# A change to a kernel

A Trainium2 kernel in raw Bass. Each change is traced through the code before it is run; then its result is given, and at the end why.

## The inputs

From the reference program:

~~~python
D_MODEL = 2048
BATCH = 1
SEQ = 512
DEPTH = 1
CHUNK = 64
N_BRANCH = 4
BRANCH_W = D_MODEL // 4
GMLP_BLOCK = 128
GMLP_GROUPS = 4
GMLP_GW = BRANCH_W // GMLP_GROUPS
HEAD_DIM = 64
N_Q_HEADS = BRANCH_W // HEAD_DIM
N_KV_HEADS = 2
Q_PER_KV = N_Q_HEADS // N_KV_HEADS
WINDOW = 128
WIN_CHUNKS = WINDOW // CHUNK
POOL_WINDOWS = (2, 4, 8, 16)
POOL_GROUPS = 4
POOL_GW = BRANCH_W // POOL_GROUPS
POOL_OUT_GW = D_MODEL // POOL_GROUPS
CONV_W = 31
D_FF = -(-8 * D_MODEL // (3 * 256)) * 256
IN_A = 2 * BRANCH_W
IN_B_Q = N_Q_HEADS * HEAD_DIM
IN_B_KV = N_KV_HEADS * HEAD_DIM
IN_B = IN_B_Q + 2 * IN_B_KV
IN_C = BRANCH_W
IN_D = 2 * BRANCH_W
D_IN = IN_A + IN_B + IN_C + IN_D
NEG = float(np.finfo(np.float32).min)
kernel_name = "hybrid_gated_parallel_mixers_chunk_causal"
_drawn_inputs = setup_inputs
def setup_inputs(seed: int = 0) -> dict:
    key = jax.random.key(seed)
    ks = jax.random.split(key, 32)
    L, D = DEPTH, D_MODEL
    def nrm(k, shape, scale):
        return jax.random.normal(k, shape, jnp.float32) * scale
    def gain(k, shape):
        return 1.0 + nrm(k, shape, 0.05)
    return {
        "x": nrm(ks[0], (BATCH, SEQ, D), 1.0),
        "norm_mix_pre": gain(ks[1], (L, D)),
        "norm_mix_post": gain(ks[2], (L, D)),
        "norm_ffn_pre": gain(ks[3], (L, D)),
        "norm_ffn_post": gain(ks[4], (L, D)),
        "w_in": nrm(ks[5], (L, D, D_IN), D ** -0.5),
        "a_vnorm_g": gain(ks[6], (L, BRANCH_W)),
        "a_vnorm_b": nrm(ks[7], (L, BRANCH_W), 0.02),
        "a_w_s": nrm(ks[8], (L, GMLP_GROUPS, GMLP_BLOCK, GMLP_BLOCK), GMLP_BLOCK ** -0.5),
        "a_b_s": gain(ks[9], (L, GMLP_GROUPS, GMLP_BLOCK)),
        "a_w_out": nrm(ks[10], (L, BRANCH_W, D), BRANCH_W ** -0.5),
        "b_sinks": nrm(ks[11], (L, N_Q_HEADS), 0.5),
        "b_w_out": nrm(ks[12], (L, BRANCH_W, D), BRANCH_W ** -0.5),
        "c_w_map": nrm(ks[13], (L, POOL_GROUPS, POOL_GW, POOL_OUT_GW), POOL_GW ** -0.5),
        "c_scale": gain(ks[14], (L, D)),
        "d_w_dw": nrm(ks[15], (L, CONV_W, BRANCH_W), CONV_W ** -0.5),
        "d_b_dw": nrm(ks[16], (L, BRANCH_W), 0.02),
        "d_ln_g": gain(ks[17], (L, BRANCH_W)),
        "d_ln_b": nrm(ks[18], (L, BRANCH_W), 0.02),
        "d_w_out": nrm(ks[19], (L, BRANCH_W, D), BRANCH_W ** -0.5),
        "w_gate": nrm(ks[20], (L, N_BRANCH, D, D), D ** -0.5),
        "b_gate": nrm(ks[21], (L, N_BRANCH, D), 0.02),
        "w_o": nrm(ks[22], (L, D, D), D ** -0.5),
        "w_ffn_in": nrm(ks[23], (L, D, 2 * D_FF), D ** -0.5),
        "w_ffn_out": nrm(ks[24], (L, D_FF, D), D_FF ** -0.5),
    }
def setup_inputs(seed=0):
    import zlib
    import numpy as np
    out = dict(_drawn_inputs(seed))
    spreads = {}
    factors = {'a_vnorm_g': 3.343,
     'a_vnorm_b': 8.0,
     'a_b_s': 3.03,
     'b_sinks': 8.0,
     'd_b_dw': 3.766,
     'd_ln_g': 2.732,
     'd_ln_b': 8.0,
     'b_gate': 8.0}
    for name, (base, spread) in spreads.items():
        noise = np.random.default_rng([zlib.crc32(name.encode()), seed]).standard_normal(out[name].shape)
        drawn = base * np.exp(spread * noise) if base else spread * noise
        out[name] = __import__('jax').numpy.asarray(drawn.astype(out[name].dtype))
    for name, factor in factors.items():
        out[name] = (out[name] * factor).astype(out[name].dtype)
    return out
~~~

## The kernel

This version passes the check below. Parts that the changes do not touch are left out, as marked.

~~~python
from contextlib import ExitStack
import numpy as np
import concourse.bass as bass
from concourse import mybir
F32 = mybir.dt.float32
F16 = mybir.dt.float16
I32 = mybir.dt.int32
ALU = mybir.AluOpType
ACT = mybir.ActivationFunctionType
AX = mybir.AxisListType
P = 128
D = 2048
S = 512
KT = D // P
BW = 512
BT = BW // P
NB = S // P
DFF = 5632
FT = DFF // P
HD = 64
CONV_W = 31
POOL_WINDOWS = (2, 4, 8, 16)
CHUNK = 64
RMS_EPS, LN_EPS = 1e-6, 1e-5
MASKED = -1e30
POOL_BLOCKS = 2
FFN_TURNS = 10
WSCALE = 256.0
UNSCALE = 1.0 / WSCALE
CW = KT * 2 * P
BRW = (3 * BT + 1) * 2 * P
OK = 11
OC = FT // OK
OW = OK * 2 * P
N_IN = 13
PAIRS = KT // 2
C_D, C_B, C_AV, C_AU, C_C = 0, 4, 7, 9, 11
C_G = N_IN
C_O = C_G + 5 * PAIRS
C_F = C_O + PAIRS
C_X = C_F + FT
C_END = C_X + OC * PAIRS
E_G = N_IN
E_O = E_G + 4 * PAIRS
E_F = E_O + PAIRS
E_X = E_F + FT
V_PRE, V_POST, V_FPRE, V_FPOST, V_CS = 0, KT, 2 * KT, 3 * KT, 4 * KT
V_BG = 5 * KT
V_DW = V_BG + 4 * KT
V_DB = V_DW + CONV_W * BT
V_LG = V_DB + BT
V_LB = V_LG + BT
NV = V_LB + BT
R_VG, R_VB, R_BS, R_SK = 0, BW, 2 * BW, 3 * BW
NR = 3 * BW + 8
HALF0, HALF1 = slice(0, 64), slice(64, 128)
class Count:
    def __init__(self):
        self.n, self.turn, self.per_turn = 0, None, 0
    def up(self):
        self.n += 1
        return self.now()
    def now(self):
        return self.n if self.turn is None else self.turn * self.per_turn + self.n
    def enter(self, turn, per_turn):
        self.turn, self.per_turn, self.start = turn, per_turn, self.n
    def leave(self, turns):
        assert self.n - self.start == self.per_turn, (self.n, self.start)
        self.n, self.turn = self.start + self.per_turn * turns, None
def at(base, per_turn=0, turn=None):
    return base if turn is None else turn * per_turn + base
def block_program(nc, x, w_in, w_gate, w_branch, w_o, w_ffn_in, w_ffn_out, vecs_d, rows_d, ws_d,
                  out, x2_spill):
    with ExitStack() as ctx:
        def sb(name, shape, dt):
            return ctx.enter_context(nc.sbuf_tensor(name, shape, dt))
        def sem(name):
            return ctx.enter_context(nc.semaphore(name))
# ... lines 79 to 83 left out
        work = sb("work", [P, 4, S], F32)
        vecs = sb("vecs", [P, NV], F32)
        rows = sb("rows", [P, NR], F32)
        wst = sb("wst", [P, BT, P], F32)
        ident = sb("ident", [P, P], F32)
        ones = sb("ones", [P, P], F32)
        mask = sb("mask", [P, 2 * P], F32)
        rinv = sb("rinv", [P, S], F32)
        std = sb("std", [P, S], F32)
        lnstat = sb("lnstat", [P, NB, 6], F32)
        lnmv = sb("lnmv", [P, NB, 2], F32)
        lnrs = sb("lnrs", [P, NB], F32)
        smax = sb("smax", [P, 4, 4], F32)
        poolfix = sb("poolfix", [P, 4, 16], F32)
        posi = sb("posi", [P, 16], I32)
        warm = sb("warm", [P, 1], F32)
        def view(region, start, n, dt, pattern=None, **sizes):
            v = region[:, start:start + n]
            if dt != F32:
                v = v.bitcast(dt)
            return v.rearrange(pattern, **sizes) if pattern else v
# ... lines 105 to 126 left out
        a_u = view(region_b, 3 * b2, b2, F32, "p (k s) -> p k s", k=BT)
        merged = view(region_b, 0, K2, F16, "p (k l s) -> p k l s", k=KT, l=2)
        h2 = merged
        ffn = x_in
        x2_back = stage[:, :, :].rearrange("p u (k s) -> p (u k) s", s=S)
        psum = ctx.enter_context(nc.psum_tensor("psum", [P, 8, S], F32))
        x_landed = [sem(f"x_landed{i}") for i in range(4)]
        vecs_landed, rows_landed, ws_landed = sem("vecs_landed"), sem("rows_landed"), sem("ws_landed")
        w_landed = [sem(f"w_landed{i}") for i in range(2)]
        res_landed = [sem(f"res_landed{i}") for i in range(2)]
        x2_spilled, x2_landed = sem("x2_spilled"), [sem(f"x2_landed{i}") for i in range(2)]
        out_stored = sem("out_stored")
        consts_ready, ident_zero, ident_ready, posi_ready = (
            sem("consts_ready"), sem("ident_zero"), sem("ident_ready"), sem("posi_ready"))
        cs_ready, wst_masked = sem("cs_ready"), sem("wst_masked")
        hi_ready, lo_ready = sem("hi_ready"), sem("lo_ready")
        tile0_done = sem("tile0_done")
        chunk_done = sem("chunk_done")
        evicted0, evicted1 = sem("evicted0"), sem("evicted1")
        sq_ready, sq_used = sem("sq_ready"), sem("sq_used")
        sum_ready, std_ready, rinv_ready = sem("sum_ready"), sem("std_ready"), sem("rinv_ready")
        xr_ready, h_hi, h_lo = sem("xr_ready"), sem("h_hi"), sem("h_lo")
        piece_hi, piece_lo = sem("piece_hi"), sem("piece_lo")
        sq_folded, mix_scaled = sem("sq_folded"), sem("mix_scaled")
        glu_ready = sem("glu_ready")
        conv_done, mean_done, centered, csq_ready, var_done, cstd_ready, cnorm_ready, silu_ready, d_hi, d_lo = (
            sem(n) for n in ("conv_done", "mean_done", "centered", "csq_ready", "var_done",
# ... lines 154 to 165 left out
        osq_ready, osq_used, osum_ready = sem("osq_ready"), sem("osq_used"), sem("osum_ready")
        x2_ready, x2sq_used, f_silu, f_ready, f_hi, f_lo, y_out, y_scaled, y_pool = (
            sem(n) for n in ("x2_ready", "x2sq_used", "f_silu", "f_ready", "f_hi", "f_lo", "y_out", "y_scaled", "y_pool"))
        act_step, dve_step, pool_step = sem("act_step"), sem("dve_step"), sem("pool_step")
        block = ctx.enter_context(nc.Block())
        @block.sync
        def _(sp):
            def load(n0, src, width=CW, per_turn=0, turn=None):
                if n0 >= 2:
                    sp.wait_ge(lo_ready, at(n0 - 1, per_turn, turn))
                sp.dma_start(stage[:, n0 % 2, 0:width], src).then_inc(w_landed[n0 % 2], 16)
            def pair_stage(n0, jj, per_turn=0, turn=None):
                j = at(jj, 2, turn)
                for b in range(4):
                    src = w_gate[jj, b] if turn is None else \
                        w_gate[bass.ds(j, 1), b].rearrange("o p n -> (o p) n")
                    load(n0 + b, src, CW, per_turn, turn)
                src = w_branch[jj] if turn is None else \
                    w_branch[bass.ds(j, 1)].rearrange("o p n -> (o p) n")
                load(n0 + 4, src, BRW, per_turn, turn)
            def one(w, i):
                return w[bass.ds(i, 1)].rearrange("o p n -> (o p) n")
# ... lines 188 to 224 left out
            def store(b):
                sp.dma_start(out[:, 2 * b:2 * b + 2, :], x2_back[:, 2 * b:2 * b + 2, :]).then_inc(out_stored, 16)
# ... lines 227 to 235 left out
        def _(pool):
# ... lines 237 to 250 left out
            pool.wait_ge(ws_landed, 16)
            pool.wait_ge(ident_ready, 1)
            pool.wait_ge(posi_ready, 1)
            nc.gpsimd.memset(wst[HALF1, :, 0:CHUNK], 0.0).then_inc(wst_masked, 1)
            pool.wait_ge(wst_masked, 1)
            for i in range(BT):
                pool.wait_ge(evicted1, i + 1)
                nc.gpsimd.tensor_tensor(glu[:, i, :], work[:, 2 * (i % 2), :], work[:, 2 * (i % 2) + 1, :],
                                        ALU.mult).then_inc(glu_ready, 1)
            pool.wait_ge(evicted1, C_C + 2)
            for g in range(BT):
                if g >= 2:
                    pool.wait_ge(win_used, g - 1)
                src = c_x[:, g, :]
                for k in range(g + 1):
                    d = 1 << k
                    dst = work[:, 2 * (g % 2) + (g - k) % 2, :]
                    nc.gpsimd.tensor_copy(dst[:, 0:d], src[:, 0:d]).then_inc(pool_step, 1)
                    step.up()
                    last = nc.gpsimd.tensor_tensor(dst[:, d:S], src[:, d:S], src[:, 0:S - d], ALU.add)
                    last.then_inc(pool_step, 1)
                    pool.wait_ge(pool_step, step.up())
                    src = dst
                pool.wait_ge(posi_ready, 2)
                nc.gpsimd.tensor_tensor(src[:, 0:16], src[:, 0:16], poolfix[:, g, :], ALU.mult).then_inc(win_ready, 1)
            for phase in range(2):
                if phase == 1:
                    pool.wait_ge(rinv_ready, 2)
                    nc.gpsimd.memset(std[:, :], 0.0).then_inc(pool_step, 1)
                    pool.wait_ge(pool_step, step.up())
                    for b in range(PAIRS):
                        pool.wait_ge(sq_ready, PAIRS + b + 1)
                        nc.gpsimd.tensor_tensor(std[:, :], std[:, :], work[:, 2 * (b % 2), :], ALU.add).then_inc(pool_step, 1)
                        pool.wait_ge(pool_step, step.up())
                        nc.gpsimd.tensor_tensor(std[:, :], std[:, :], work[:, 2 * (b % 2) + 1, :], ALU.add).then_inc(x2sq_used, 1)
                        pool.wait_ge(x2sq_used, b + 1)
                if phase == 0:
                    pool.wait_ge(m_lo, KT)
                else:
                    pool.wait_ge(f_lo, 1)
                nc.gpsimd.memset(std[:, :], 0.0).then_inc(pool_step, 1)
                pool.wait_ge(pool_step, step.up())
                with pool.Fori(0, PAIRS) as turn:
                    step.enter(turn, 1)
                    for t in range(2):
                        pool.wait_ge(osq_ready, at(2 * PAIRS * phase + t + 1, 2, turn))
                        if t == 1:
                            pool.wait_ge(pool_step, step.up())
                        ins = nc.gpsimd.tensor_tensor(std[:, :], std[:, :], work[:, t, :], ALU.add)
                        ins.then_inc(pool_step if t == 0 else osq_used, 1)
                    pool.wait_ge(osq_used, at(PAIRS * phase + 1, 1, turn))
                step.leave(PAIRS)
            pool.wait_ge(rinv_ready, 4)
            pool.wait_ge(x2_landed[1], 16)
            pool.wait_ge(evicted1, E_X + PAIRS)
            for b in range(PAIRS - POOL_BLOCKS, PAIRS):
                two = slice(2 * b, 2 * b + 2)
                nc.gpsimd.tensor_tensor(ffn[:, two, :], ffn[:, two, :],
                                        rinv[:, :].unsqueeze(1).to_broadcast([P, 2, S]), ALU.mult).then_inc(pool_step, 1)
                pool.wait_ge(pool_step, step.up())
                nc.gpsimd.tensor_tensor(x2_back[:, two, :], x2_back[:, two, :], ffn[:, two, :], ALU.add).then_inc(y_pool, 1)
        @block.scalar
        def _(act):
            step = Count()
            def hi(n0, width=CW, per_turn=0, turn=None):
                act.wait_ge(w_landed[n0 % 2], at(16 * (n0 // 2 + 1), 8 * per_turn, turn))
                if n0 >= 2:
                    act.wait_ge(chunk_done, at(n0 - 1, per_turn, turn))
                nc.scalar.activation(whi[:, n0 % 2, 0:width], stage[:, n0 % 2, 0:width], ACT.Copy,
                                     scale=WSCALE).then_inc(hi_ready, 1)
            def hi_pieces(n0):
                act.wait_ge(w_landed[n0 % 2], 16 * (n0 // 2 + 1))
                if n0 >= 2:
                    act.wait_ge(chunk_done, n0 - 1)
                for i in range(4):
                    at_ = slice(i * CW // 4, (i + 1) * CW // 4)
                    nc.scalar.activation(whi[:, n0 % 2, at_], stage[:, n0 % 2, at_], ACT.Copy,
                                         scale=WSCALE).then_inc(piece_hi if i < 3 else hi_ready, 1)
            def evict0(e0, dst, func=ACT.Identity, per_turn=0, turn=None, **kw):
                act.wait_ge(tile0_done, at(e0 + 1, per_turn, turn))
                nc.scalar.activation(dst, psum[:, 0, :], func, scale=UNSCALE, **kw).then_inc(evicted0, 1)
            def evict1(n0, dst, func=ACT.Identity, per_turn=0, turn=None, **kw):
                act.wait_ge(chunk_done, at(n0 + 1, per_turn, turn))
                nc.scalar.activation(dst, psum[:, 1, :], func, scale=UNSCALE, **kw).then_inc(evicted1, 1)
            def mean_root(src, n, eps, done, value, ready):
                act.wait_ge(done, value)
                nc.scalar.activation(std[:, :], src, ACT.Sqrt, scale=1.0 / n, bias=eps).then_inc(ready, 1)
            def load_sqrt_table():
                nc.scalar.activation(warm[:, :], ones[:, 0:1], ACT.Sqrt).then_inc(act_step, 1)
            act.wait_ge(consts_ready, 1)
            load_sqrt_table()
            for b in range(PAIRS):
                if b % 2 == 0:
                    act.wait_ge(x_landed[b // 2], 16)
                if b >= 2:
                    act.wait_ge(sq_used, b - 1)
                nc.scalar.activation(work[:, 2 * (b % 2):2 * (b % 2) + 2, :], x_in[:, 2 * b:2 * b + 2, :],
                                     ACT.Square).then_inc(sq_ready, 1)
            mean_root(psum[:, 7, :], D, RMS_EPS, sum_ready, 1, std_ready)
            hi_pieces(0)
            for k in range(KT):
                act.wait_ge(xr_ready, k // 2 + 1)
                nc.scalar.activation(h[:, k, 0, :], work[:, k % 4, :], ACT.Copy,
                                     scale=vecs[:, V_PRE + k:V_PRE + k + 1]).then_inc(h_hi, 1)
            def exp_part(u):
                act.wait_ge(s_shift, u + 1)
                lo_key = 0 if u >= 2 else P
                nc.scalar.activation(prob[:, u % 2, :, lo_key:], prob[:, u % 2, :, lo_key:], ACT.Exp).then_inc(exp_ready, 1)
                nc.scalar.activation(smax[:, 1, :], smax[:, 1, :], ACT.Exp).then_inc(exp_ready, 1)
            def evict_prob_t(u):
                act.wait_ge(pt_done, u + 1)
                if u >= 2:
                    act.wait_ge(pv_done, u - 1)
                m0 = 0 if u >= 2 else 1
                nc.scalar.activation(prob_t[:, u % 2, m0:, :], psum[:, 4 + m0:6, :], ACT.Copy).then_inc(pt_ready, 1)
            def heads_high(u):
                m, g = u // 2, u % 2
                half = HALF1 if g else HALF0
                act.wait_ge(pv_done, u + 1)
                nc.scalar.activation(b_out[half, :, 0, m * P:m * P + P],
                                     psum[half, 6, :].rearrange("p (k q) -> p k q", k=4), ACT.Copy).then_inc(b_hi, 1)
            def tasks(k):
                if k == 16:
                    act.wait_ge(centered, 1)
                    nc.scalar.activation(work[:, :, :], conv[:, :, :], ACT.Square).then_inc(csq_ready, 1)
                if k == 15:
                    act.wait_ge(vt_done, 1)
# ... lines 378 to 456 left out
            def norm_pair(n0, e0, dst, gain, j0, phase, pairs_before, pairs_per_turn, per_turn, turn):
                for t in range(2):
# ... lines 459 to 462 left out
                    else:
                        act.wait_ge(chunk_done, at(n0 + 1, per_turn, turn))
                    nc.scalar.activation(work[:, t, :], psum[:, t, :], ACT.Square, scale=UNSCALE).then_inc(osq_ready, 1)
                    j = at(j0 + t, 2 * pairs_per_turn, turn)
                    d = dst[:, j, :] if turn is None else dst[:, bass.ds(j, 1), :].rearrange("p o s -> p (o s)")
                    g = vecs[:, gain + j:gain + j + 1] if turn is None else vecs[:, bass.ds(j + gain, 1)]
                    nc.scalar.activation(d, psum[:, t, :], ACT.Copy, scale=g).then_inc(evicted1 if t else evicted0, 1)
            def o_chunk(n0, e0, j0, pairs_before, turn):
                hi(n0 + 1, CW, 2, turn)
                norm_pair(n0, e0, mix, V_POST, j0, 0, pairs_before, 2, 2, turn)
            act.wait_ge(act_step, 1)
            load_sqrt_table()
            o_chunk(C_O, E_O, 0, 0, None)
            o_chunk(C_O + 1, E_O + 1, 2, 1, None)
            with act.Fori(0, PAIRS // 2 - 1) as turn:
                o_chunk(C_O + 2, E_O + 2, 4, 2, turn)
                o_chunk(C_O + 3, E_O + 3, 6, 3, turn)
            mean_root(psum[:, 7, :], D, RMS_EPS, osum_ready, 1, std_ready)
            hi_pieces(C_F + 1)
            for b in range(PAIRS):
                act.wait_ge(x2_ready, 2 * b + 2)
                for k in (2 * b, 2 * b + 1):
                    nc.scalar.activation(h2[:, k, 0, :], res[:, k, :], ACT.Copy,
                                         scale=vecs[:, V_FPRE + k:V_FPRE + k + 1]).then_inc(h_hi, 1)
                if b >= 2:
                    act.wait_ge(x2sq_used, b - 1)
                nc.scalar.activation(work[:, 2 * (b % 2):2 * (b % 2) + 2, :], res[:, 2 * b:2 * b + 2, :],
                                     ACT.Square).then_inc(sq_ready, 1)
            mean_root(psum[:, 7, :], D, RMS_EPS, sum_ready, 2, std_ready)
            hi_pieces(C_F + 2)
            def ffn_chunk(n0, j0, width, turn):
                if n0 > C_F + 1:
                    hi(n0 + 1, width, 2, turn)
                w = 2 * ((n0 - C_F) % 2)
                act.wait_ge(evicted0, at(E_F + j0 + 1, 2, turn))
                nc.scalar.activation(work[:, w, :], work[:, w, :], ACT.Silu, scale=UNSCALE).then_inc(f_silu, 1)
                act.wait_ge(f_ready, at(j0 + 1, 2, turn))
                j = at(j0, 2, turn)
                dst = f[:, j, 0, :] if turn is None else \
                    f[:, bass.ds(j, 1), 0, :].rearrange("p o s -> p (o s)")
                nc.scalar.activation(dst, work[:, w, :], ACT.Copy).then_inc(f_hi, 1)
            ffn_chunk(C_F, 0, CW, None)
            ffn_chunk(C_F + 1, 1, CW, None)
# ... lines 506 to 510 left out
            def out_pair(n0, e0, j0, pairs_before, last, turn):
                for c in range(OC):
                    if not (last and c == OC - 1):
                        hi(n0 + c + 1, OW, OC, turn)
                if pairs_before == 0:
                    act.wait_ge(f_lo, FT)
                norm_pair(n0 + OC - 1, e0, ffn, V_FPOST, j0, 1, pairs_before, 1, OC, turn)
            act.wait_ge(act_step, 2)
            load_sqrt_table()
            out_pair(C_X, E_X, 0, 0, False, None)
            with act.Fori(0, PAIRS - 2) as turn:
                out_pair(C_X + OC, E_X + 1, 2, 1, False, turn)
            out_pair(C_END - OC, E_X + PAIRS - 1, KT - 2, PAIRS - 1, True, None)
            mean_root(psum[:, 7, :], D, RMS_EPS, osum_ready, 2, std_ready)
        @block.vector
        def _(dve):
            step = Count()
            V = nc.vector
            def lo(n0, width=CW, per_turn=0, turn=None):
                dve.wait_ge(hi_ready, at(n0 + 1, per_turn, turn))
                V.scalar_tensor_tensor(out=wlo[:, n0 % 2, 0:width], in0=stage[:, n0 % 2, 0:width], scalar=WSCALE,
                                       in1=whi[:, n0 % 2, 0:width], op0=ALU.mult, op1=ALU.subtract).then_inc(lo_ready, 1)
            def lo_piece(n0, i, done):
                at_ = slice(i * CW // 4, (i + 1) * CW // 4)
                if i < 3:
                    dve.wait_ge(piece_hi, done + i + 1)
                else:
                    dve.wait_ge(hi_ready, n0 + 1)
                V.scalar_tensor_tensor(out=wlo[:, n0 % 2, at_], in0=stage[:, n0 % 2, at_], scalar=WSCALE,
                                       in1=whi[:, n0 % 2, at_], op0=ALU.mult, op1=ALU.subtract).then_inc(piece_lo if i < 3 else lo_ready, 1)
            def inverse_root(value):
                dve.wait_ge(std_ready, value)
                V.reciprocal(rinv[:, :], std[:, :]).then_inc(rinv_ready, 1)
                dve.wait_ge(rinv_ready, value)
            dve.wait_ge(vecs_landed, 16)
            for v0, v1 in ((V_POST, V_FPRE), (V_FPOST, V_BG)):
                V.tensor_scalar(vecs[:, v0:v1], vecs[:, v0:v1], UNSCALE, None, ALU.mult).then_inc(cs_ready, 1)
            dve.wait_ge(posi_ready, 1)
            for g, w in enumerate(POOL_WINDOWS):
# ... lines 550 to 552 left out
            dve.wait_ge(dve_step, step.now())
            V.reciprocal(poolfix[:, :, :], poolfix[:, :, :]).then_inc(dve_step, 1)
            dve.wait_ge(dve_step, step.up())
            for g, w in enumerate(POOL_WINDOWS):
# ... lines 557 to 560 left out
            for b in range(PAIRS):
                dve.wait_ge(sq_ready, b + 1)
                w = 2 * (b % 2)
                V.tensor_tensor(work[:, w, :], work[:, w, :], work[:, w + 1, :], ALU.add).then_inc(sq_folded, 1)
            def scaled(b):
                if b >= 2:
                    dve.wait_ge(h_lo, 2 * (b - 1))
                V.tensor_tensor(work[:, 2 * (b % 2):2 * (b % 2) + 2, :], x_in[:, 2 * b:2 * b + 2, :],
                                rinv[:, :].unsqueeze(1).to_broadcast([P, 2, S]), ALU.mult).then_inc(xr_ready, 1)
            inverse_root(1)
            scaled(0)
            for b in range(PAIRS):
                if b % 2 == 0:
                    lo_piece(0, b // 2, 0)
                if b + 1 < PAIRS:
                    scaled(b + 1)
                dve.wait_ge(xr_ready, b + 1)
                for k in (2 * b, 2 * b + 1):
                    dve.wait_ge(h_hi, k + 1)
                    V.scalar_tensor_tensor(out=h[:, k, 1, :], in0=work[:, k % 4, :],
                                           scalar=vecs[:, V_PRE + k:V_PRE + k + 1], in1=h[:, k, 0, :],
                                           op0=ALU.mult, op1=ALU.subtract).then_inc(h_lo, 1)
            def softmax(u):
                m = u // 2
# ... lines 585 to 592 left out
                V.scalar_tensor_tensor(out=pu, in0=bank, scalar=float(HD) ** -0.5,
                                       in1=mask[:, k0:].unsqueeze(1).to_broadcast([P, 4, keys]),
                                       op0=ALU.mult, op1=ALU.add).then_inc(s_used, 1)
                dve.wait_ge(s_used, u + 1)
                V.tensor_reduce(smax[:, 0, :], pu, AX.X, ALU.max).then_inc(dve_step, 1)
# ... lines 598 to 616 left out
            def heads_low(u):
                m = u // 2
                half = HALF1 if u % 2 else HALF0
                dve.wait_ge(b_hi, u + 1)
                V.tensor_tensor(b_out[half, :, 1, m * P:m * P + P],
                                psum[half, 6, :].rearrange("p (k q) -> p k q", k=4),
                                b_out[half, :, 0, m * P:m * P + P], ALU.subtract).then_inc(b_lo, 1)
# ... lines 624 to 640 left out
            def value_stats(m):
                dve.wait_ge(av_done, m + 1)
                V.bn_stats(lnstat[:, m, :], psum[:, 7, :]).then_inc(dve_step, 1)
                dve.wait_ge(dve_step, step.up())
                V.bn_aggr(lnmv[:, m, :], lnstat[:, m, :]).then_inc(lnvar_ready, 1)
                dve.wait_ge(lnvar_ready, m + 1)
                V.tensor_scalar(a_vn[:, m, :], psum[:, 7, :], lnmv[:, m, 0:1], None, ALU.subtract).then_inc(av_used, 1)
# ... lines 648 to 744 left out
            def pair_stage(n0, jj, task=None, per_turn=0, turn=None):
                for b in range(4):
                    if task:
                        tasks(2 * (n0 + b))
                    lo(n0 + b + 1, BRW if b == 3 else CW, per_turn, turn)
                    if task:
                        tasks(2 * (n0 + b) + 1)
                merge(n0, jj, CW, per_turn, turn)
# ... lines 753 to 765 left out
            dve.wait_ge(cs_ready, 2)
            def add_mix(b):
                if b % 4 == 0:
                    dve.wait_ge(res_landed[b // 4], 16)
                two = slice(2 * b, 2 * b + 2)
                V.tensor_tensor(mix[:, two, :], mix[:, two, :],
                                rinv[:, :].unsqueeze(1).to_broadcast([P, 2, S]), ALU.mult).then_inc(mix_scaled, 1)
                dve.wait_ge(mix_scaled, b + 1)
                V.tensor_tensor(res[:, two, :], res[:, two, :], mix[:, two, :], ALU.add).then_inc(x2_ready, 2)
            add_mix(0)
            for b in range(PAIRS):
                if b % 2 == 0:
                    lo_piece(C_F + 1, b // 2, 6)
# ... lines 779 to 781 left out
                for k in (2 * b, 2 * b + 1):
                    dve.wait_ge(h_hi, KT + k + 1)
                    V.scalar_tensor_tensor(out=h2[:, k, 1, :], in0=res[:, k, :],
                                           scalar=vecs[:, V_FPRE + k:V_FPRE + k + 1], in1=h2[:, k, 0, :],
                                           op0=ALU.mult, op1=ALU.subtract).then_inc(h_lo, 1)
            inverse_root(3)
            def ffn_chunk(n0, j0, width, turn):
                if n0 > C_F + 1:
                    lo(n0 + 1, width, 2, turn)
                w = 2 * ((n0 - C_F) % 2)
                bank = 2 if n0 == C_F + 1 else 0
                if j0 >= 2:
                    dve.wait_ge(f_lo, at(j0 - 1, 2, turn))
                if n0 > C_F + 1:
                    dve.wait_ge(tile0_done, at(E_F + j0 + 1, 2, turn))
                else:
                    dve.wait_ge(chunk_done, n0 + 1)
                V.tensor_tensor(work[:, w, :], psum[:, bank, :], rinv[:, :], ALU.mult).then_inc(evicted0, 1)
                if n0 > C_F + 1:
                    dve.wait_ge(chunk_done, at(n0 + 1, 2, turn))
                V.scalar_tensor_tensor(out=work[:, w + 1, :], in0=psum[:, bank + 1, :], scalar=UNSCALE, in1=rinv[:, :],
                                       op0=ALU.mult, op1=ALU.mult).then_inc(evicted1, 1)
                if n0 == C_F:
                    for i in range(4):
                        lo_piece(C_F + 2, i, 9)
                dve.wait_ge(evicted1, at(E_F + j0 + 1, 2, turn))
                dve.wait_ge(f_silu, at(j0 + 1, 2, turn))
                V.tensor_tensor(work[:, w, :], work[:, w, :], work[:, w + 1, :], ALU.mult).then_inc(f_ready, 1)
                if n0 == C_F:
                    dve.wait_ge(x2_spilled, 64)
                dve.wait_ge(f_ready, at(j0 + 1, 2, turn))
                dve.wait_ge(f_hi, at(j0 + 1, 2, turn))
                j = at(j0, 2, turn)
                fj = f[:, j] if turn is None else f[:, bass.ds(j, 1)].rearrange("p o l s -> p (o l) s")
                V.tensor_tensor(fj[:, 1, :], work[:, w, :], fj[:, 0, :], ALU.subtract).then_inc(f_lo, 1)
            ffn_chunk(C_F, 0, CW, None)
            ffn_chunk(C_F + 1, 1, CW, None)
# ... lines 819 to 828 left out
            inverse_root(4)
            for b in range(PAIRS - POOL_BLOCKS):
                if b % 4 == 0:
                    dve.wait_ge(x2_landed[b // 4], 16)
                two = slice(2 * b, 2 * b + 2)
                V.tensor_tensor(ffn[:, two, :], ffn[:, two, :],
                                rinv[:, :].unsqueeze(1).to_broadcast([P, 2, S]), ALU.mult).then_inc(y_scaled, 1)
                dve.wait_ge(y_scaled, b + 1)
                V.tensor_tensor(x2_back[:, two, :], x2_back[:, two, :], ffn[:, two, :], ALU.add).then_inc(y_out, 1)
        @block.tensor
        def _(pe):
            mm = nc.tensor.matmul
            def three(bank, w_at, slot, hk, start, stop):
                high = whi[:, slot, w_at:w_at + P]
                mm(psum[:, bank, :], high, hk[0], start=start, stop=False)
                mm(psum[:, bank, :], high, hk[1], start=False, stop=False)
                return mm(psum[:, bank, :], wlo[:, slot, w_at:w_at + P], hk[0], start=False, stop=stop)
            def gemm(n0, e0, src, per_turn=0, turn=None, e_per_turn=0, kts=KT, k_from=0,
                     start=True, stop=True, middle=None, ready=None):
                slot = n0 % 2
                if n0 not in (1, C_F + 2):
                    pe.wait_ge(lo_ready, at(n0 + 1, per_turn, turn))
                for t in range(2):
                    if start and e0 >= 1:
                        pe.wait_ge(evicted1 if t else evicted0, at(e0, e_per_turn, turn))
                    for k in range(kts):
                        if ready and t == 0:
                            ready(k)
                        hk = (src[:, k_from + k, 0, :], src[:, k_from + k, 1, :])
                        last = three(t, (2 * k + t) * P, slot, hk, start and k == 0, stop and k == kts - 1)
                    if t == 0:
                        if stop:
                            last.then_inc(tile0_done, 1)
                        if middle:
                            middle()
                    else:
                        last.then_inc(chunk_done, 1)
            def first_chunk():
                for k in range(KT):
                    if k == 3 * KT // 4:
                        pe.wait_ge(lo_ready, 1)
                    elif k % 4 == 0:
                        pe.wait_ge(piece_lo, k // 4 + 1)
                    pe.wait_ge(h_lo, k + 1)
                    for t in range(2):
                        last = three(t, (2 * k + t) * P, 0, (h[:, k, 0, :], h[:, k, 1, :]), k == 0, k == KT - 1)
                        if k == KT - 1:
                            last.then_inc(chunk_done if t else tile0_done, 1)
            def first_ffn_chunks():
                pe.wait_ge(lo_ready, C_F + 1)
                pe.wait_ge(evicted0, E_F)
                pe.wait_ge(evicted1, E_F)
                chunks = (C_F, C_F + 1)
                for k, n in ([(k, n) for k in range(FFN_TURNS) for n in chunks] +
                             [(k, n) for n in chunks for k in range(FFN_TURNS, KT)]):
                    if n == C_F:
                        pe.wait_ge(h_lo, KT + k + 1)
                    elif k == 3 * KT // 4:
                        pe.wait_ge(lo_ready, C_F + 2)
                    elif k % 4 == 0:
                        pe.wait_ge(piece_lo, 6 + k // 4 + 1)
                    for t in range(2):
                        last = three(2 * (n - C_F) + t, (2 * k + t) * P, n % 2, (h2[:, k, 0, :], h2[:, k, 1, :]),
                                     k == 0, k == KT - 1)
                        if k == KT - 1:
                            last.then_inc(chunk_done if t else tile0_done, 1)
                    if k == KT - 1 and n == C_F:
                        pe.wait_ge(x2sq_used, PAIRS)
                        mm(psum[:, 7, :], ones[:, :], std[:, :], start=True, stop=True).then_inc(sum_ready, 1)
            def scores(u):
                m, g = u // 2, u % 2
                half = HALF1 if g else HALF0
                k0 = 0 if m else P
                if u >= 1:
                    pe.wait_ge(s_used, u)
                for p in range(4):
                    last = mm(psum[:, 2 + p // 2, (p % 2) * 2 * P + k0:(p % 2) * 2 * P + 2 * P],
                              query[half, p, m * P:m * P + P], key[half, (m - 1) * P + k0:m * P + P], start=True, stop=True)
                last.then_inc(s_done, 1)
            def prob_transposes(u):
                m0 = 0 if u >= 2 else 1
                pe.wait_ge(prob_ready, u + 1)
                if u >= 1:
                    pe.wait_ge(pt_ready, u)
                for kb in range(m0, 2):
                    for p in range(4):
                        last = nc.tensor.transpose(psum[:, 4 + kb, p * P:p * P + P], prob[:, u % 2, p, kb * P:kb * P + P], ident[:, :])
                last.then_inc(pt_done, 1)
# ... lines 917 to 983 left out
                                      src[:, bass.ds(at(g, 1, turn), 1), l, :].rearrange("p o s -> p (o s)") for l in range(2)]
                            else:
                                hk = (src[:, k, 0, :], src[:, k, 1, :])
                            last = three(2 + i % 6, (2 * (w0 + k) + t) * P, slot, hk, k == 0, k == kts - 1)
                        last.then_inc(y_ready if i < 7 else chunk_done, 1)
            pe.wait_ge(consts_ready, 4)
            for b in range(PAIRS):
                pe.wait_ge(sq_folded, b + 1)
                mm(psum[:, 7, :], ones[:, :], work[:, 2 * (b % 2), :], start=(b == 0),
                   stop=(b == PAIRS - 1)).then_inc(sum_ready if b == PAIRS - 1 else sq_used, 1)
            first_chunk()
            pe.wait_ge(ident_ready, 1)
            def pieces_of_chunk_1(k):
                if k == 3 * KT // 4:
                    pe.wait_ge(lo_ready, 2)
                elif k % 4 == 0:
                    pe.wait_ge(piece_lo, 3 + k // 4 + 1)
            for n in range(1, N_IN):
# ... lines 1002 to 1012 left out
            def pair_stage(n0, e0, jj, per_turn=0, turn=None):
                for b in range(4):
                    gemm(n0 + b, e0 + b, h, per_turn, turn, 8)
                branch(n0 + 4, jj, per_turn, turn)
# ... lines 1017 to 1020 left out
            def merged_ready_at(k):
                pe.wait_ge(m_lo, k + 1)
            gemm(C_O, E_O, merged, ready=merged_ready_at)
            gemm(C_O + 1, E_O + 1, merged)
            with pe.Fori(0, PAIRS // 2 - 1) as turn:
                for t in range(2):
                    gemm(C_O + 2 + t, E_O + 2 + t, merged, 2, turn, 2)
            pe.wait_ge(osq_used, PAIRS)
            mm(psum[:, 7, :], ones[:, :], std[:, :], start=True, stop=True).then_inc(osum_ready, 1)
            pe.wait_ge(std_ready, 2)
            first_ffn_chunks()
            def pieces_of_third_ffn_chunk(k):
                if k == 3 * KT // 4:
                    pe.wait_ge(lo_ready, C_F + 3)
                elif k % 4 == 0:
                    pe.wait_ge(piece_lo, 9 + k // 4 + 1)
# ... lines 1037 to 1040 left out
                    gemm(C_F + 4 + t, E_F + 4 + t, h2, 2, turn, 2)
            with pe.Fori(0, PAIRS) as turn:
                for c in range(OC):
                    pe.wait_ge(f_lo, OK * (c + 1))
                    gemm(C_X + c, E_X, f, OC, turn, 1, kts=OK, k_from=OK * c, start=(c == 0), stop=(c == OC - 1))
            pe.wait_ge(osq_used, 2 * PAIRS)
            mm(psum[:, 7, :], ones[:, :], std[:, :], start=True, stop=True).then_inc(osum_ready, 1)
def _chunks(w, order):
    k = w.shape[0] // P
    w = w[:, order].reshape(k, P, -1, 2 * P)
    return np.ascontiguousarray(w.transpose(2, 1, 0, 3)).reshape(-1, P, k * 2 * P)
def kernel(**inputs):
    from concourse import bacc
# ... lines 1054 to 1071 left out
    def by_tile(v):
        return v.reshape(-1, P).T
# ... lines 1074 to 1084 left out
    args = [nc.dram_tensor(n, v.shape, mybir.dt.from_np(v.dtype), kind="ExternalInput").ap() for n, v in arrays.items()]
    out = nc.dram_tensor("out_t", (P, KT, S), F32, kind="ExternalOutput").ap()
    x2_spill = nc.dram_tensor("x2_spill", (P, KT, S), F32).ap()
# ... lines 1088 to 1092 left out
~~~

## The check

Each version is built for the chip and then run in the instruction-level simulator with its race detector on. The run must end, and the outputs must be finite and agree with the reference within bounds. A version can fail by a data race, a semaphore race, a deadlock, NaN or inf, wrong values, a read of memory that it has not written, or a refusal by the build. The simulator fills memory that was never written with NaN and refuses most reads of bytes that still belong to an earlier tile. The race detector takes semaphore waits and drains, with what follows from them, as order. Queue order serves between TensorE's matmuls and transposes, except in the row-tile case below; on another engine it does not order a compute instruction's write after an earlier compute instruction's read, whatever the distance. It also counts as data races, when nothing orders them, two engines on one PSUM bank and 32-partition quadrant, reads included; two matmuls from different row tiles of one tiling mode into one bank and quadrant; and two Pool instructions in which different Q7 cores both read or both write the same 16 partitions, the cores being counted from each operand's start partition. A wait on an engine's compute instruction covers its earlier compute instructions. Most reads of SBUF or PSUM bytes last written under another tensor's name are refused, padding included.

## Change 1, to the kernel above

~~~diff
--- before.py
+++ after.py
@@ -88,7 +88,9 @@
         ident = sb("ident", [P, P], F32)
         ones = sb("ones", [P, P], F32)
         mask = sb("mask", [P, 2 * P], F32)
-        rinv = sb("rinv", [P, S], F32)
+        rms = sb("rms", [P, 4, NB], F32)
+        irms = sb("irms", [P, 4, NB], F32)
+        rinv_sb = sb("rinv_sb", [P, S], F32)
         std = sb("std", [P, S], F32)
         lnstat = sb("lnstat", [P, NB, 6], F32)
         lnmv = sb("lnmv", [P, NB, 2], F32)
@@ -130,6 +132,7 @@
         ffn = x_in
         x2_back = stage[:, :, :].rearrange("p u (k s) -> p (u k) s", s=S)
         psum = ctx.enter_context(nc.psum_tensor("psum", [P, 8, S], F32))
+        rinv = psum[:, 6, :]
         x_landed = [sem(f"x_landed{i}") for i in range(4)]
         vecs_landed, rows_landed, ws_landed = sem("vecs_landed"), sem("rows_landed"), sem("ws_landed")
         w_landed = [sem(f"w_landed{i}") for i in range(2)]
@@ -144,7 +147,8 @@
         chunk_done = sem("chunk_done")
         evicted0, evicted1 = sem("evicted0"), sem("evicted1")
         sq_ready, sq_used = sem("sq_ready"), sem("sq_used")
-        sum_ready, std_ready, rinv_ready = sem("sum_ready"), sem("std_ready"), sem("rinv_ready")
+        sum_ready, rms_ready, rinv_ready = sem("sum_ready"), sem("rms_ready"), sem("rinv_ready")
+        irms_ready, rinv_copied = sem("irms_ready"), sem("rinv_copied")
         xr_ready, h_hi, h_lo = sem("xr_ready"), sem("h_hi"), sem("h_lo")
         piece_hi, piece_lo = sem("piece_hi"), sem("piece_lo")
         sq_folded, mix_scaled = sem("sq_folded"), sem("mix_scaled")
@@ -275,7 +279,7 @@
                 nc.gpsimd.tensor_tensor(src[:, 0:16], src[:, 0:16], poolfix[:, g, :], ALU.mult).then_inc(win_ready, 1)
             for phase in range(2):
                 if phase == 1:
-                    pool.wait_ge(rinv_ready, 2)
+                    pool.wait_ge(osum_ready, 1)
                     nc.gpsimd.memset(std[:, :], 0.0).then_inc(pool_step, 1)
                     pool.wait_ge(pool_step, step.up())
                     for b in range(PAIRS):
@@ -287,7 +291,7 @@
                 if phase == 0:
                     pool.wait_ge(m_lo, KT)
                 else:
-                    pool.wait_ge(f_lo, 1)
+                    pool.wait_ge(sum_ready, 2)
                 nc.gpsimd.memset(std[:, :], 0.0).then_inc(pool_step, 1)
                 pool.wait_ge(pool_step, step.up())
                 with pool.Fori(0, PAIRS) as turn:
@@ -300,13 +304,13 @@
                         ins.then_inc(pool_step if t == 0 else osq_used, 1)
                     pool.wait_ge(osq_used, at(PAIRS * phase + 1, 1, turn))
                 step.leave(PAIRS)
-            pool.wait_ge(rinv_ready, 4)
+            pool.wait_ge(rinv_copied, 2)
             pool.wait_ge(x2_landed[1], 16)
             pool.wait_ge(evicted1, E_X + PAIRS)
             for b in range(PAIRS - POOL_BLOCKS, PAIRS):
                 two = slice(2 * b, 2 * b + 2)
                 nc.gpsimd.tensor_tensor(ffn[:, two, :], ffn[:, two, :],
-                                        rinv[:, :].unsqueeze(1).to_broadcast([P, 2, S]), ALU.mult).then_inc(pool_step, 1)
+                                        rinv_sb[:, :].unsqueeze(1).to_broadcast([P, 2, S]), ALU.mult).then_inc(pool_step, 1)
                 pool.wait_ge(pool_step, step.up())
                 nc.gpsimd.tensor_tensor(x2_back[:, two, :], x2_back[:, two, :], ffn[:, two, :], ALU.add).then_inc(y_pool, 1)
         @block.scalar
@@ -335,6 +339,9 @@
             def mean_root(src, n, eps, done, value, ready):
                 act.wait_ge(done, value)
                 nc.scalar.activation(std[:, :], src, ACT.Sqrt, scale=1.0 / n, bias=eps).then_inc(ready, 1)
+            def norm_root(i, src, done, value):
+                act.wait_ge(done, value)
+                nc.scalar.activation(rms[:, i, :], src, ACT.Sqrt, scale=1.0 / D, bias=RMS_EPS).then_inc(rms_ready, 1)
             def load_sqrt_table():
                 nc.scalar.activation(warm[:, :], ones[:, 0:1], ACT.Sqrt).then_inc(act_step, 1)
             act.wait_ge(consts_ready, 1)
@@ -346,7 +353,7 @@
                     act.wait_ge(sq_used, b - 1)
                 nc.scalar.activation(work[:, 2 * (b % 2):2 * (b % 2) + 2, :], x_in[:, 2 * b:2 * b + 2, :],
                                      ACT.Square).then_inc(sq_ready, 1)
-            mean_root(psum[:, 7, :], D, RMS_EPS, sum_ready, 1, std_ready)
+            norm_root(0, psum[:, 2:2 + NB, 0], sum_ready, 1)
             hi_pieces(0)
             for k in range(KT):
                 act.wait_ge(xr_ready, k // 2 + 1)
@@ -477,7 +484,7 @@
             with act.Fori(0, PAIRS // 2 - 1) as turn:
                 o_chunk(C_O + 2, E_O + 2, 4, 2, turn)
                 o_chunk(C_O + 3, E_O + 3, 6, 3, turn)
-            mean_root(psum[:, 7, :], D, RMS_EPS, osum_ready, 1, std_ready)
+            norm_root(1, psum[:, 7, 0:NB], osum_ready, 1)
             hi_pieces(C_F + 1)
             for b in range(PAIRS):
                 act.wait_ge(x2_ready, 2 * b + 2)
@@ -488,7 +495,7 @@
                     act.wait_ge(x2sq_used, b - 1)
                 nc.scalar.activation(work[:, 2 * (b % 2):2 * (b % 2) + 2, :], res[:, 2 * b:2 * b + 2, :],
                                      ACT.Square).then_inc(sq_ready, 1)
-            mean_root(psum[:, 7, :], D, RMS_EPS, sum_ready, 2, std_ready)
+            norm_root(2, psum[:, 7, 0:NB], sum_ready, 2)
             hi_pieces(C_F + 2)
             def ffn_chunk(n0, j0, width, turn):
                 if n0 > C_F + 1:
@@ -521,7 +528,9 @@
             with act.Fori(0, PAIRS - 2) as turn:
                 out_pair(C_X + OC, E_X + 1, 2, 1, False, turn)
             out_pair(C_END - OC, E_X + PAIRS - 1, KT - 2, PAIRS - 1, True, None)
-            mean_root(psum[:, 7, :], D, RMS_EPS, osum_ready, 2, std_ready)
+            norm_root(3, psum[:, 7, 0:NB], osum_ready, 2)
+            act.wait_ge(rinv_ready, 4)
+            nc.scalar.activation(rinv_sb[:, :], rinv, ACT.Copy).then_inc(rinv_copied, 1)
         @block.vector
         def _(dve):
             step = Count()
@@ -539,8 +548,8 @@
                 V.scalar_tensor_tensor(out=wlo[:, n0 % 2, at_], in0=stage[:, n0 % 2, at_], scalar=WSCALE,
                                        in1=whi[:, n0 % 2, at_], op0=ALU.mult, op1=ALU.subtract).then_inc(piece_lo if i < 3 else lo_ready, 1)
             def inverse_root(value):
-                dve.wait_ge(std_ready, value)
-                V.reciprocal(rinv[:, :], std[:, :]).then_inc(rinv_ready, 1)
+                dve.wait_ge(rms_ready, value)
+                V.reciprocal(irms[:, value - 1, :], rms[:, value - 1, :]).then_inc(irms_ready, 1)
                 dve.wait_ge(rinv_ready, value)
             dve.wait_ge(vecs_landed, 16)
             for v0, v1 in ((V_POST, V_FPRE), (V_FPOST, V_BG)):
@@ -566,7 +575,7 @@
                 if b >= 2:
                     dve.wait_ge(h_lo, 2 * (b - 1))
                 V.tensor_tensor(work[:, 2 * (b % 2):2 * (b % 2) + 2, :], x_in[:, 2 * b:2 * b + 2, :],
-                                rinv[:, :].unsqueeze(1).to_broadcast([P, 2, S]), ALU.mult).then_inc(xr_ready, 1)
+                                rinv.unsqueeze(1).to_broadcast([P, 2, S]), ALU.mult).then_inc(xr_ready, 1)
             inverse_root(1)
             scaled(0)
             for b in range(PAIRS):
@@ -769,7 +778,7 @@
                     dve.wait_ge(res_landed[b // 4], 16)
                 two = slice(2 * b, 2 * b + 2)
                 V.tensor_tensor(mix[:, two, :], mix[:, two, :],
-                                rinv[:, :].unsqueeze(1).to_broadcast([P, 2, S]), ALU.mult).then_inc(mix_scaled, 1)
+                                rinv.unsqueeze(1).to_broadcast([P, 2, S]), ALU.mult).then_inc(mix_scaled, 1)
                 dve.wait_ge(mix_scaled, b + 1)
                 V.tensor_tensor(res[:, two, :], res[:, two, :], mix[:, two, :], ALU.add).then_inc(x2_ready, 2)
             add_mix(0)
@@ -785,6 +794,8 @@
                                            scalar=vecs[:, V_FPRE + k:V_FPRE + k + 1], in1=h2[:, k, 0, :],
                                            op0=ALU.mult, op1=ALU.subtract).then_inc(h_lo, 1)
             inverse_root(3)
+            V.tensor_copy(rinv_sb[:, :], rinv).then_inc(rinv_copied, 1)
+            dve.wait_ge(rinv_copied, 1)
             def ffn_chunk(n0, j0, width, turn):
                 if n0 > C_F + 1:
                     lo(n0 + 1, width, 2, turn)
@@ -796,10 +807,10 @@
                     dve.wait_ge(tile0_done, at(E_F + j0 + 1, 2, turn))
                 else:
                     dve.wait_ge(chunk_done, n0 + 1)
-                V.tensor_tensor(work[:, w, :], psum[:, bank, :], rinv[:, :], ALU.mult).then_inc(evicted0, 1)
+                V.tensor_tensor(work[:, w, :], psum[:, bank, :], rinv_sb[:, :], ALU.mult).then_inc(evicted0, 1)
                 if n0 > C_F + 1:
                     dve.wait_ge(chunk_done, at(n0 + 1, 2, turn))
-                V.scalar_tensor_tensor(out=work[:, w + 1, :], in0=psum[:, bank + 1, :], scalar=UNSCALE, in1=rinv[:, :],
+                V.scalar_tensor_tensor(out=work[:, w + 1, :], in0=psum[:, bank + 1, :], scalar=UNSCALE, in1=rinv_sb[:, :],
                                        op0=ALU.mult, op1=ALU.mult).then_inc(evicted1, 1)
                 if n0 == C_F:
                     for i in range(4):
@@ -832,7 +843,7 @@
                     dve.wait_ge(x2_landed[b // 4], 16)
                 two = slice(2 * b, 2 * b + 2)
                 V.tensor_tensor(ffn[:, two, :], ffn[:, two, :],
-                                rinv[:, :].unsqueeze(1).to_broadcast([P, 2, S]), ALU.mult).then_inc(y_scaled, 1)
+                                rinv.unsqueeze(1).to_broadcast([P, 2, S]), ALU.mult).then_inc(y_scaled, 1)
                 dve.wait_ge(y_scaled, b + 1)
                 V.tensor_tensor(x2_back[:, two, :], x2_back[:, two, :], ffn[:, two, :], ALU.add).then_inc(y_out, 1)
         @block.tensor
@@ -863,6 +874,18 @@
                             middle()
                     else:
                         last.then_inc(chunk_done, 1)
+            def token_sums(src, at_, start, stop):
+                for m in range(NB):
+                    last = mm(at_(m), src[:, m * P:m * P + P], ones[:, 0:1], start=start, stop=stop)
+                return last
+            def gathered_sums(done):
+                token_sums(std, lambda m: psum[:, 7, m:m + 1], True, True).then_inc(done, 1)
+            def spread(i):
+                pe.wait_ge(irms_ready, i + 1)
+                for m in range(NB):
+                    last = mm(psum[:, 6, m * P:m * P + P], irms[:, i, m:m + 1].to_broadcast([P, P]), ident[:, :],
+                              start=True, stop=True)
+                last.then_inc(rinv_ready, 1)
             def first_chunk():
                 for k in range(KT):
                     if k == 3 * KT // 4:
@@ -894,7 +917,9 @@
                             last.then_inc(chunk_done if t else tile0_done, 1)
                     if k == KT - 1 and n == C_F:
                         pe.wait_ge(x2sq_used, PAIRS)
-                        mm(psum[:, 7, :], ones[:, :], std[:, :], start=True, stop=True).then_inc(sum_ready, 1)
+                        gathered_sums(sum_ready)
+                    if k == FFN_TURNS + 1 and n == C_F + 1:
+                        spread(2)
             def scores(u):
                 m, g = u // 2, u % 2
                 half = HALF1 if g else HALF0
@@ -987,12 +1012,13 @@
                             last = three(2 + i % 6, (2 * (w0 + k) + t) * P, slot, hk, k == 0, k == kts - 1)
                         last.then_inc(y_ready if i < 7 else chunk_done, 1)
             pe.wait_ge(consts_ready, 4)
+            pe.wait_ge(ident_ready, 1)
             for b in range(PAIRS):
                 pe.wait_ge(sq_folded, b + 1)
-                mm(psum[:, 7, :], ones[:, :], work[:, 2 * (b % 2), :], start=(b == 0),
-                   stop=(b == PAIRS - 1)).then_inc(sum_ready if b == PAIRS - 1 else sq_used, 1)
+                token_sums(work[:, 2 * (b % 2), :], lambda m: psum[:, 2 + m, 0:1], b == 0,
+                           b == PAIRS - 1).then_inc(sum_ready if b == PAIRS - 1 else sq_used, 1)
+            spread(0)
             first_chunk()
-            pe.wait_ge(ident_ready, 1)
             def pieces_of_chunk_1(k):
                 if k == 3 * KT // 4:
                     pe.wait_ge(lo_ready, 2)
@@ -1026,8 +1052,8 @@
                 for t in range(2):
                     gemm(C_O + 2 + t, E_O + 2 + t, merged, 2, turn, 2)
             pe.wait_ge(osq_used, PAIRS)
-            mm(psum[:, 7, :], ones[:, :], std[:, :], start=True, stop=True).then_inc(osum_ready, 1)
-            pe.wait_ge(std_ready, 2)
+            gathered_sums(osum_ready)
+            spread(1)
             first_ffn_chunks()
             def pieces_of_third_ffn_chunk(k):
                 if k == 3 * KT // 4:
@@ -1044,7 +1070,8 @@
                     pe.wait_ge(f_lo, OK * (c + 1))
                     gemm(C_X + c, E_X, f, OC, turn, 1, kts=OK, k_from=OK * c, start=(c == 0), stop=(c == OC - 1))
             pe.wait_ge(osq_used, 2 * PAIRS)
-            mm(psum[:, 7, :], ones[:, :], std[:, :], start=True, stop=True).then_inc(osum_ready, 1)
+            gathered_sums(osum_ready)
+            spread(3)
 def _chunks(w, order):
     k = w.shape[0] // P
     w = w[:, order].reshape(k, P, -1, 2 * P)
~~~

### Trace

1. Hunks in order.
- SBUF `rinv` is replaced by `rms`, `irms` [128,4,4] and `rinv_sb` [128,512].
- `rinv = psum[:, 6, :]`, bank 6.
- `std_ready` gives way to `rms_ready`, `irms_ready`, `rinv_copied`.
- Pool: waits before `std` memsets become `osum_ready>=1`, `sum_ready>=2`; the tail waits `rinv_copied>=2` and reads `rinv_sb`.
- ACT: `norm_root(i)` reads banks 2..5 column 0 (i=0) or bank 7 columns 0:4, writes `rms[:, i]`; a final copy of bank 6 into `rinv_sb`.
- DVE: `inverse_root` writes `irms`; `scaled`, `add_mix` and the tail read bank 6; a copy to `rinv_sb` after `inverse_root(3)`; `ffn_chunk` reads `rinv_sb`.
- PE: `token_sums`, `gathered_sums`, `spread` (writes bank 6); `spread(2)` inside `first_ffn_chunks`; `ident_ready` wait moved up; `pe.wait_ge(std_ready, 2)` removed.

2. Shapes and values. `mm(at_(m), src[:, m*P:m*P+P], ones[:, 0:1])` gives [128,1]: the partition sum for token 128m+p. `spread` uses lhsT[k,j] = irms[k,m] and rhs `ident`, so out[j,n] = irms[n,m]: column 128m+n holds that token's inverse root on every partition. The arithmetic matches the old `rinv`. The stationary operand with a zero step is new; the Trainium skill does not say whether the build takes it, and this stays open.

3. Accumulation flags. Norm 0: groups m=0..3 sit in banks 2,3,4,5, `start` at b=0, `stop` at b=7, one group per bank. `gathered_sums` and `spread` put four single matmuls with `start=True, stop=True` in one bank; each start clears bits, not data, and nothing accumulates afterwards. Closed by the flags.

4. PSUM operand legality. `scaled`, `add_mix` and the tail take one SBUF input and bank 6. `ffn_chunk` already has a PSUM input, and takes `rinv_sb` as the second. Pool reads `rinv_sb`, in SBUF, first written by the DVE copy. Each operand is allowed for its engine.

5. Norm 0. PE `sum_ready`=1, ACT `norm_root(0)` raises `rms_ready`=1, DVE raises `irms_ready`=1, `spread(0)` raises `rinv_ready`=1, DVE waits for it, then `scaled(0..7)` reads bank 6. Is bank 6 or banks 2..5 rewritten too early? `first_chunk` writes banks 0,1 and waits `h_lo>=16` at k=15, an instruction after `scaled(7)`, so later PE writes follow those reads; `irms_ready>=1` follows ACT's read of banks 2..5. Both close.

6. Norm 1. Pool's memset at phase 1 now waits `osum_ready>=1`, raised by the last matmul of `gathered_sums`, the reader of `std`; ACT no longer writes `std` here. Closed. The removed `std_ready>=2` wait guarded bank 7; `spread(1)` waits `irms_ready>=2`, which follows ACT's read of bank 7 through `rms_ready`. Earlier readers of bank 6 in heads and merge are partly left out; `m_lo>=16` is waited in `gemm(C_O)` before `spread(1)`. The DVE call `inverse_root(2)` is in lines left out.

7. Norm 2, order in `first_ffn_chunks`. With FFN_TURNS=10: k=0..9 interleaved, then n=C_F for k=10..15, `gathered_sums(sum_ready)` at k=15, then n=C_F+1 from k=10, `spread(2)` at k=11. Does it overwrite bank 6 under `add_mix`? PE waited `h_lo>=32` at k=15, which DVE raises after `h_hi>=32`, raised after `x2_ready>=16`, the end of `add_mix(7)`. Closed.
Cycle? `spread(2)` needs `irms_ready>=3`: ACT's `norm_root(2)` needs `sum_ready>=2`, already issued; DVE reaches `inverse_root(3)` after its b loop, whose `lo_piece(C_F+1, 0..3)` hang on `hi_pieces(C_F+1)`, issued before ACT's b loop. No wait points back at k>11.
Pool's `sum_ready>=2` follows the read of `std`. Pool then waits `osq_ready>=17` before reading `work`.

8. The DVE copy `V.tensor_copy(rinv_sb, rinv)` follows `rinv_ready>=3` and is waited with `rinv_copied>=1` before `ffn_chunk` reads. PE is then writing banks 2,3, and ACT touches no bank 6 there. `spread(3)` rewrites bank 6 after `irms_ready>=4`, a later DVE instruction. Closed.

9. Norm 3, writes. `gathered_sums` after `osq_used>=16`; the last reader of bank 7 was `norm_root(2)`, covered by `irms_ready>=3`. ACT's final write to `rinv_sb` follows `rinv_ready>=4`, hence `irms_ready>=4`, which covers DVE's `ffn_chunk` reads of `rinv_sb`. Pool waits `rinv_copied>=2`: increments are DVE's (1) then ACT's (2), ordered by that same chain.

10. Norm 3, reads of bank 6. ACT: `act.wait_ge(rinv_ready, 4)` then `nc.scalar.activation(rinv_sb[:, :], rinv, ACT.Copy)`, reading bank 6 on all 128 partitions. DVE: `inverse_root(4)` ends in `dve.wait_ge(rinv_ready, value)` with value 4, then for b=0 waits `x2_landed[0]>=16` and runs `V.tensor_tensor(ffn[:, two, :], ffn[:, two, :], rinv.unsqueeze(1)...)`, reading bank 6 on all 128 partitions; b=1..5 do likewise. Is either read ordered with the other? DVE's waits in this loop are `x2_landed` and `y_scaled`; its only `rinv_copied` wait is for value 1, long past. `x2_landed` is raised by DMAs into `stage`; the lines that issue them are left out, and no printed line ties them to `rinv_copied`, with no hunk touching the sync block. ACT waits on nothing from DVE after `rinv_ready>=4`. Both engines are released by the same increment of `spread(3)`. The Trainium skill, "PSUM — Partial Sum Buffer", states that a ScalarE read and a VectorE read of one bank and quadrant collide, and the check counts this as a data race, reads included. The pair is unordered on every schedule.

11. Ranking. Steps 3 to 9 close. The broadcast lhsT in step 2 could be refused at build, which would come first but is only possible. Step 10 rests on printed lines and depends on no timing. The run is expected to reach the final norm and be reported there for a PSUM bank conflict on bank 6 between ACT's copy and DVE's scaling.

Verdict before the run: it fails with a data race (chance of passing: 7 in 100).

### Result

The version failed with a data race.

~~~text
PsumBankConflict: PSUM bank conflict (core 0): DVE READ(psum) and the earlier Activation READ(psum) both use PSUM bank 6, partitions 0-31, and nothing orders them: the earlier instruction is Activation instruction #506 and engine DVE is only synchronized with Activation instructions through #505.
Prior Instruction I-1470 : ACT Activation wait:S[rinv_ready]>=4 out=[dt.float32@rinv_sb_set:[[512, 128], [1, 512]]] in=[dt.float32@psum_set+3072:[[4096, 128], [1, 512]], 0, 1, 0] func=ActivationFunctionType.Copy  update:S[rinv_copied]++1
Current Instruction I-2736 : DVE TensorTensor wait:S[x2_landed0]>=16 out=[dt.float32@region_b_set:[[8192, 128], [1, 1024]]] in=[dt.float32@region_b_set:[[8192, 128], [1, 1024]], dt.float32@psum_set+3072:[[4096, 128], [0, 2], [1, 512]]] op=AluOpType.mult  update:S[y_scaled]++1
~~~

## Trying a fix

Step 10 found this fault. The prior instruction I-1470 is the Activation copy (#506) out of bank 6, which raises `rinv_copied` to 2. I-2736 is the first DVE multiply of the tail. DVE is synchronized only through #505, so a wait for that second `rinv_copied` is missing.

~~~diff
--- before.py
+++ after.py
@@ -839,4 +839,5 @@
                 lo(C_END - OC + c + 1, OW)
             inverse_root(4)
+            dve.wait_ge(rinv_copied, 2)
             for b in range(PAIRS - POOL_BLOCKS):
                 if b % 4 == 0:
~~~

All six tail multiplies of bank 6 now come after the Activation copy. `rinv_copied` rises exactly twice, first from DVE and then from Activation, and the copy waits only on `rinv_ready` at 4, which `spread(3)` raises before this wait matters, so no cycle arises. Bank 6 has no other printed pair of unordered readers. The remaining risk is a second fault at the tail or in the final values, which the first report would have hidden. Chance of passing: 88 in 100.

The patched version passed the check.

The run confirms the added `dve.wait_ge(rinv_copied, 2)` and shows no second fault hidden behind the first; the patched version was not run on a chip. The wait cures the fault, since it separates the two reads of bank 6. It gives up the overlap of the Activation copy with the first tail multiply. DVE could instead make that copy itself, as it does after `inverse_root(3)`.

## Why change 1 failed

Two engines may not use one PSUM bank and 32-partition quadrant unordered, reads included: the check says so, and so does the Trainium skill, "PSUM — Partial Sum Buffer". By that page a chip is harmed too: overlapping ScalarE and VectorE reads raise `PSUM_COLLISION` and mostly return wrong data. Before the change `rinv` lay in SBUF, and the Activation engine had no copy of it to make.

The trace in hindsight. Step 10 decided it, and it holds. The doubt of steps 2 and 11 about `to_broadcast([P, P])` as stationary operand is settled for the build and the simulator: the failing version built and ran as far as the tail, and the patched version, which keeps the operand, passed. Step 10's reservation about the left-out `x2_landed` loads is settled by the message, which finds no order after the copy. Step 6 rested on left-out heads, merge and `inverse_root(2)` lines; the patched version leaves them unchanged and passed.

To carry over. When a change moves a shared read-only operand from SBUF into a PSUM bank, list every engine that reads that bank after each write and find what orders each pair of engines that share a 32-partition quadrant, a wait or a chain of waits. Release by the same semaphore value does not order two engines, and reads by two engines on one PSUM bank and quadrant conflict unless something else orders them.
